# A change to a kernel

A Trainium2 kernel in raw Bass. Each change is traced through the code before it is run; then its result is given, and at the end why.

## The inputs

From the reference program:

~~~python
D_MODEL = 1024
BATCH = 1
SEQ = 256
DEPTH = 1
HEAD_DIM_A = 64
N_HEADS_A = 8
WIDTH_A = N_HEADS_A * HEAD_DIM_A
DILATED_BRANCHES = ((128, 1), (512, 4), (2048, 16))
N_HEADS_B = 8
QK_NOPE_DIM = 64
QK_ROPE_DIM = 32
V_HEAD_DIM = 64
QK_HEAD_DIM_B = QK_NOPE_DIM + QK_ROPE_DIM
Q_LORA_RANK = 768
KV_LORA_RANK = 256
WIDTH_B = N_HEADS_B * V_HEAD_DIM
ROPE_THETA = 10000.0
MIX_WIDTH = WIDTH_A + WIDTH_B
D_FF = 4 * D_MODEL
REL_BUCKETS = 32
REL_MAX_DIST = 2048
Q_BLOCK = 128
EPS = 1e-6
IN_SPLITS = (WIDTH_A, WIDTH_A, WIDTH_A, Q_LORA_RANK, KV_LORA_RANK, QK_ROPE_DIM)
IN_WIDTH = sum(IN_SPLITS)
DEPTH_2 = 2
PLE_DIM = 256
N_HEADS = 16
HEAD_DIM = 64
ATT_DIM = N_HEADS * HEAD_DIM
NSA_KV_HEADS = 4
NSA_KV_DIM = NSA_KV_HEADS * HEAD_DIM
CMP_BLOCK = 32
CMP_STRIDE = 16
CMP_HIDDEN = 256
SEL_BLOCK = 64
SEL_TOPN = 16
WINDOW = 512
NSA_Q_BLOCK = 64
NSA_PROJ = ATT_DIM + 6 * NSA_KV_DIM + 3 * N_HEADS
MOBA_KV_HEADS = 4
MOBA_KV_DIM = MOBA_KV_HEADS * HEAD_DIM
MOBA_BLOCK = 256
def setup_inputs(seed=0):
    out = dict(first_inputs(seed))
    for name, value in second_inputs(seed + 1).items():
        if name != "x":
            out[name + "_2"] = value
    return out
def setup_inputs(seed=0):
    import zlib
    import numpy as np
    out = dict(_drawn_inputs(seed))
    spreads = {}
    factors = {'qnorm_a_g': 4.199,
     'knorm_a_g': 4.011,
     'cq_norm_g': 5.852,
     'ckv_norm_g': 3.437,
     'qnorm_b_g': 3.586,
     'knorm_b_g': 3.232,
     'ln_ple_2': 5.016,
     'a_q_norm_2': 6.274,
     'a_k_norm_2': 4.851,
     'a_ck_pos_2': 7.173,
     'kv_norm_2': 3.31,
     'k_norm_shared_2': 5.31,
     'b_q_norm_2': 5.324,
     'moe_b_group_2': 6.15,
     'moe_b_expert_2': 3.996}
    for name, (base, spread) in spreads.items():
        noise = np.random.default_rng([zlib.crc32(name.encode()), seed]).standard_normal(out[name].shape)
        drawn = base * np.exp(spread * noise) if base else spread * noise
        out[name] = jnp.asarray(drawn.astype(out[name].dtype))
    for name, factor in factors.items():
        out[name] = (out[name] * factor).astype(out[name].dtype)
    return out
~~~

## The kernel

This version passes the check below. Parts that the changes do not touch are left out, as marked.

~~~python
import math
import numpy as np
TOKENS, TILES, P = 256, 2, 128
D_MODEL, KB = 1024, 8
HEADS_A, DIM_A = 8, 64
Q_RANK, KV_RANK, NOPE, ROPE = 768, 256, 64, 32
DIM_B = NOPE + ROPE
IN_WIDTH = 3 * HEADS_A * DIM_A + Q_RANK + KV_RANK + ROPE
NSA_WIDTH = 1024 + 6 * 256 + 48
HEADS, KV_HEADS, DIM = 16, 4, 64
N_CMP, CMP_PAD = 15, 16
EXPERTS, GROUPS, PER_GROUP = 32, 4, 8
# ... lines 13 to 19 stand in the diff
for _name, _width in (("ident", 128), ("dist", SPAN), ("causal", SPAN), ("cmp_bias", 512), ("cmp_valid", 128),
# ... lines 21 to 32 left out
    def put(name, value, rows=P):
        at, width = TABLE[name]
# ... lines 35 to 42 left out
    end = np.arange(CMP_PAD) * 16 + 31
# ... lines 44 to 52 left out
    count = ((d <= 128).astype(int) + (d % 4 == 0) + (d % 16 == 0)) * real
# ... lines 54 to 61 left out
def build_program(nc, a, out):
# ... lines 63 to 69 left out
    def sb(name, shape, dt=F32):
        return ctx.enter_context(nc.sbuf_tensor(name, shape, dt))
    def sem(name):
# ... lines 73 to 86 stand in the diff
    table = sb("table", [P, TABLE_WIDTH])
    stat = sb("stat", [P, 1400])
# ... lines 89 to 99 stand in the diff
        return table[0:n, at:at + width]
    ident = const("ident")
    proj = arena[:, 0:2 * 2624].rearrange("p (t n) -> p t n", t=TILES)
# ... lines 103 to 109 stand in the diff
    ple_gate = arena[:, 2048:4096].rearrange("p (t n) -> p t n", t=TILES)
    ple_tmp = arena[:, 4096:6144].rearrange("p (t n) -> p t n", t=TILES)
    token_weight = arena[:, 0:EXPERTS * TOKENS].rearrange("p (e n) -> p e n", e=EXPERTS)
    gains = {}
    for name in ("norm_mix_g", "norm_ffn_g", "ln_mix0", "ln_ffn0", "ln_ple0", "kv_norm", "ln_mix1", "ln_ffn1",
                 "ln_ple1"):
        gains[name] = sb(f"gain_{name}", [P, KB])
    gain_cq, gain_ckv = sb("gain_cq", [P, 6]), sb("gain_ckv", [P, 2])
# ... lines 118 to 126 left out
    embed = sb("embed", [P, 2, TILES, 256])
# ... lines 128 to 158 left out
    cw_dram = nc.dram_tensor("cw_dram", [2, EXPERTS, TOKENS], F32).ap()
    x_loaded, table_loaded, small_loaded, stored = (
        sem(n) for n in ("x_loaded", "table_loaded", "small_loaded", "stored"))
# ... lines 162 to 167 stand in the diff
    squares_summed, roots_taken, rows_scaled = sem("squares_summed"), sem("roots_taken"), sem("rows_scaled")
    turned, act_turned, dve_turned = sem("turned"), sem("act_turned"), sem("dve_turned")
    lin_made, act_took, dve_took = sem("lin_made"), sem("act_took"), sem("dve_took")
    squared, sums_ready, scale_ready = sem("squared"), sem("sums_ready"), sem("scale_ready")
    dve_step, pool_step, mix_step = sem("dve_step"), sem("pool_step"), sem("mix_step")
    bias_row_made, bias_row_ready = sem("bias_row_made"), sem("bias_row_ready")
    gains_scaled = sem("gains_scaled")
    pos_turned, pos_ready = sem("pos_turned"), sem("pos_ready")
    toep_spread, toep_ready = sem("toep_spread"), sem("toep_ready")
# ... lines 177 to 181 left out
    OPEN = 2
# ... lines 183 to 185 left out
        sem(n) for n in ("c_scores", "c_scored", "c_shifted", "c_exped", "c_probs", "c_turned", "cT_ready",
                         "c_values", "c_taken"))
    doubled, cmp_turned, blocks_made, cmp_hid_made, gelu_done = (
        sem(n) for n in ("doubled", "cmp_turned", "blocks_made", "cmp_hid_made", "gelu_done"))
    cmp_out_made, cmp_rows_ready, kc_turned, kcT_ready, gates_ready = (
        sem(n) for n in ("cmp_out_made", "cmp_rows_ready", "kc_turned", "kcT_ready", "gates_ready"))
    blocks_cleared = sem("blocks_cleared")
    acc_cleared = sem("acc_cleared")
    logits_made, shifted, exped, cw_ready, cw_turned, cwT_ready, cw_stored, cw_spread = (
        sem(n) for n in ("logits_made", "shifted", "exped", "cw_ready", "cw_turned", "cwT_ready", "cw_stored",
                         "cw_spread"))
    hid_made, bent, hid_scaled, hid_high, hid_ready, down_made, units_added = (
# ... lines 198 to 236 stand in the diff
    def turn(source, k, dests):
# ... lines 238 to 246 stand in the diff
    stat_at = [0]
# ... lines 248 to 251 left out
        roots.append(dict(m=len(roots), sum=v[0], root=v[1], mean=v[2], tmp=v[3], first=v[4], scale=v[5], dim=dim))
        return roots[-1]
    norms = []
    def norm(sources):
        n = dict(m=len(norms), parts=[(s, d, w, root(TILES, w)) for s, d, w in sources],
                 sums=sum(len(x["parts"]) for x in norms) * TILES,
                 scaled=sum(len(x["parts"]) for x in norms) * TILES)
# ... lines 259 to 313 stand in the diff
    mix_steps = [0]
    def heads(view, n, d):
        return view.rearrange("p t (h d) -> p t h d", d=d)
    def scales(r, lo, n):
        return r["scale"].rearrange("p (t h) -> p t h", t=TILES)[:, :, lo:lo + n]
    def attention(times, dim, operands, cores, mix_at, mix_per_core):
# ... lines 320 to 323 left out
        per = dict(staged=len(operands), front_turned=len(operands),
# ... lines 325 to 332 left out
        return dict(src=src, scale=scale, stage=stage, dest=dest, n=n, banks=banks, gain=gain, engine=engine)
# ... lines 334 to 352 left out
        dict(kT=kT2, shared=True, v=nvw, bias="alibi", gate=2, add=True)], 0, [3, 3])
# ... lines 354 to 363 left out
    for name, src in (("norm_ffn_g", a["norm_ffn_g"]),
                      ("ln_mix0", a["ln_mix_2"][0]), ("ln_ffn0", a["ln_ffn_2"][0]), ("ln_ple0", a["ln_ple_2"][0]),
                      ("kv_norm", a["kv_norm_2"]), ("ln_mix1", a["ln_mix_2"][1]), ("ln_ffn1", a["ln_ffn_2"][1]),
                      ("ln_ple1", a["ln_ple_2"][1])):
# ... lines 368 to 370 left out
    for i, src in enumerate((a["qnorm_a_g"], a["knorm_a_g"], a["a_q_norm_2"][0], a["a_k_norm_2"][0, 0],
                             a["a_k_norm_2"][0, 1], a["a_k_norm_2"][0, 2], a["b_q_norm_2"][0],
                             a["k_norm_shared_2"])):
# ... lines 374 to 392 left out
        for i, (src, dest, width, r) in enumerate(n["parts"]):
# ... lines 394 to 406 left out
    def dve_root(dve, r, signal=None):
# ... lines 408 to 413 left out
        last = nc.vector.tensor_tensor(r["scale"], r["first"], r["tmp"], ALU.mult)
        if signal is None:
            dve_link(dve, last)
        else:
            last.then_inc(signal, 1)
    def dve_norm(dve, n):
        for i, (src, dest, _, r) in enumerate(n["parts"]):
            dve_root(dve, r)
            for t in range(TILES):
                nc.vector.tensor_scalar(dest[:, t, :], src[:, t, :], r["scale"][:, t:t + 1], None,
                                        ALU.mult).then_inc(rows_scaled, 1)
# ... lines 425 to 432 stand in the diff
                    mm = nc.tensor.transpose(bank[:, b, kk * 256 + t * P:kk * 256 + (t + 1) * P],
                                             j["view"][:, t, j["j"] + kk, :], ident)
# ... lines 435 to 489 stand in the diff
            if n:
                eng.wait_ge(took_sem(engine), n)
    def pool_attention(pool, s):
        b, n_op = s["base"], len(s["operands"])
        with pool.Fori(0, s["times"]) as i:
            for o, x in enumerate(s["operands"]):
                pool.wait_ge(front_turned, b["front_turned"] + i * n_op)
                for t in range(TILES):
                    last = nc.gpsimd.tensor_tensor(
# ... lines 499 to 512 left out
                            mm = nc.tensor.matmul(to, x["stage"][:, t, r, :], ident, start=True, stop=True)
                        else:
                            mm = nc.tensor.transpose(to, x["stage"][:, t, r, :], ident)
# ... lines 516 to 596 left out
                last = nc.vector.tensor_scalar(to, src, x["gain"], None, ALU.mult)
# ... lines 598 to 638 left out
                    nc.vector.tensor_tensor(share4, share4, gates[:, :, ds(i * 4, 4), core["gate"]],
                                            ALU.mult).then_inc(mix_step, 1)
# ... lines 641 to 712 left out
        place_of, uses = unit_slot(u)
        per_stage = (UNITS - place_of + RAW - 1) // RAW
        return sum(per_stage * in_width(q) // 64 for q in range(s)) + uses * in_width(s) // 64
    def down_landed_at(s, u):
        place_of, uses = unit_slot(u)
        return 16 * (s * ((UNITS - place_of + RAW - 1) // RAW) + uses)
    def sp_units(sp, s):
        if s == 0:
            w_in = [a["w_ff1"].rearrange("(p k) (u n) -> p u k n", k=KB, n=P)]
            w_down = a["w_ff2"].rearrange("(u p) n -> p u n", p=P)
        else:
            w_in = [a[w][s - 1].rearrange("e (p k) f -> p e k f", k=KB) for w in ("moe_w_gate_2", "moe_w_up_2")]
            w_down = a["moe_w_down_2"][s - 1].rearrange("e p n -> p e n")
        def load_in(at, u):
            for q, w in enumerate(w_in):
                sp.dma_start(raw[:, at, q * 1024:(q + 1) * 1024].rearrange("p (k n) -> p k n", k=KB),
                             w[:, u]).then_inc(in_landed[at], 16)
# ... lines 730 to 745 stand in the diff
                load_in(u, i * RAW + (u + RAW))
                sp.wait_ge(down_split, OPEN + UNITS * s + u + i * RAW)
                load_down((u + 2) % RAW, i * RAW + (u + 2))
        for u in (27, 28):
            sp.wait_ge(in_split, UNITS * s + u + 1)
            load_in(u % RAW, u + RAW)
            sp.wait_ge(down_split, OPEN + UNITS * s + u)
            load_down((u + 2) % RAW, u + 2)
        sp.wait_ge(down_split, OPEN + UNITS * s + 29)
# ... lines 755 to 803 left out
        def step(u, i=0, last=UNITS):
# ... lines 805 to 830 left out
        def step(u, i=0):
# ... lines 832 to 876 left out
        src = cw_dram[layer].rearrange("e n -> (e n)")
# ... lines 878 to 951 left out
    def pe_moe_and_ple(pe, layer):
# ... lines 953 to 967 left out
        wait_turned(pe, t_ple[layer])
        pe_linear(pe, l_gate[layer])
    def act_moe_and_ple(act, layer):
        act_norm(act, n_moe[layer])
        take_turn(act, t_moe[layer], "act")
        act_split_rows(act, t_moe[layer], layer + 1)
# ... lines 974 to 979 stand in the diff
        take_linear(act, l_embed[layer], "act")
        take_turn(act, t_ple[layer], "act")
        take_linear(act, l_gate[layer], "act")
        act.wait_ge(ple_done, 2 * (layer + 1))
    def dve_moe_and_ple(dve, layer):
# ... lines 985 to 987 left out
# ... lines 988 to 998 stand in the diff
            nc.vector.tensor_tensor(ple_tmp[:, t], ple_gate[:, t], ple_y[:, t], ALU.mult).then_inc(gated, 1)
# ... lines 1000 to 1002 left out
# ... lines 1003 to 1018 stand in the diff
            sp.dma_start(h[:, t, :], a["x"][0, t * P:(t + 1) * P, :]).then_inc(x_loaded, 16)
        for n in range(unit_at[0]):
# ... lines 1021 to 1044 left out
        for dest, src in small:
# ... lines 1046 to 1096 left out
    def _(pe):
# ... lines 1098 to 1137 left out
        wait_turned(pe, t_nsa)
        pe_linear(pe, l_nsa)
        wait_took(pe, l_nsa)
        for i in range(2):
            pe.wait_ge(doubled, i + 1)
            for gr in range(4):
                for t in range(TILES):
                    mm = nc.tensor.transpose(
                        bank[:, 2 * i + gr // 2, (gr % 2) * 256 + t * P:(gr % 2) * 256 + (t + 1) * P],
# ... lines 1147 to 1159 stand in the diff
            pe.wait_ge(gelu_done, i + 1)
            for gr in range(4):
                for c in range(2):
                    mm = nc.tensor.matmul(bank[0:CMP_PAD, 6 + i, gr * 64:(gr + 1) * 64],
                                          cmp_hid[:, i, c, gr * CMP_PAD:(gr + 1) * CMP_PAD], cmp_w2[:, i, c, :],
                                          start=c == 0, stop=c == 1)
            mm.then_inc(cmp_out_made, 1)
        pe.wait_ge(cmp_rows_ready, 1)
        for gr in range(4):
            mm = nc.tensor.transpose(bank[0:64, 4, gr * CMP_PAD:(gr + 1) * CMP_PAD], cmp_kv[:, 0, gr, :],
# ... lines 1170 to 1191 left out
    def _(act):
        def squares(dest, src, last=False):
# ... lines 1194 to 1197 left out
        act.dma_start(gains["norm_mix_g"][:, :], a["norm_mix_g"].rearrange("(p k) -> p k", k=KB),
                      allow_slow_non_contiguous=True).then_inc(table_loaded, 16)
# ... lines 1200 to 1205 stand in the diff
        act.wait_ge(angle_ready, 1)
# ... lines 1207 to 1211 left out
        wait_took(act, l_in)
        act_norm(act, n_lat)
# ... lines 1214 to 1219 stand in the diff
        take_linear(act, l_ukv, "act")
        wait_took(act, l_uq + l_ukv)
        act.wait_ge(sums_ready, 1)
# ... lines 1223 to 1228 left out
        act.wait_ge(sums_ready, 3)
        act_root(act, r_bq)
# ... lines 1231 to 1237 stand in the diff
        act_split_rows(act, t_ffn, 0)
        act_first_units(act, 0)
# ... lines 1240 to 1245 stand in the diff
        for t in range(TILES):
            squares(work[:, t * 1024:(t + 1) * 1024], proj[:, t, 0:1024])
        for t in range(TILES):
            for q, c0 in enumerate((1536, 2048)):
                squares(work[:, 2048 + q * 512 + t * 256:2304 + q * 512 + t * 256], proj[:, t, c0:c0 + 256],
                        last=t == 1 and q == 1)
        nc.scalar.activation(gates[:, :, :, :].rearrange("p t h b -> p t (h b)"), proj[:, :, 2560:2608],
                             ACT.Sigmoid).then_inc(gates_ready, 1)
        for i in range(2):
            act.wait_ge(cmp_hid_made, i + 1)
            nc.scalar.activation(cmp_hid[:, i].rearrange("p c n -> p (c n)"), bank[:, 4 + i, 0:128],
                                 ACT.Gelu_apprx_tanh).then_inc(gelu_done, 1)
        act.wait_ge(sums_ready, 4)
        act_root(act, r_nsa)
# ... lines 1260 to 1269 stand in the diff
        wait_took(act, l_kv + l_q)
        for t in range(TILES):
            squares(work[:, t * 1024:(t + 1) * 1024], moba_q[:, t, :])
        for t in range(TILES):
            squares(work[:, 2048 + t * 256:2304 + t * 256], moba_kv[:, t, 0:256], last=t == 1)
# ... lines 1275 to 1281 stand in the diff
    def _(dve):
# ... lines 1283 to 1287 left out
        dve.sem_inc(c_scored, OPEN)
# ... lines 1289 to 1294 stand in the diff
        wait_small(dve)
# ... lines 1296 to 1304 left out
        for t in range(TILES):
            last = v.tensor_scalar(rope[:, 0, t], const("inv_freq"), posf[:, t:t + 1], None, ALU.mult)
# ... lines 1307 to 1314 left out
        for src, part_of, dest in ((0, p1, 2), (2, p2, 3), (3, p3, 2)):
# ... lines 1316 to 1322 left out
        wait_took(dve, l_in)
        dve_norm(dve, n_lat)
# ... lines 1325 to 1330 stand in the diff
        take_linear(dve, l_ukv, "dve")
        dve_root(dve, r_a, scale_ready)
        dve.wait_ge(squared, 4)
        v.tensor_reduce(r_bq["sum"], work[:, 0:1536].rearrange("p (h d) -> p h d", d=96), AX.X,
                        ALU.add).then_inc(sums_ready, 1)
        v.tensor_reduce(stat[:, 1390:1392], work[:, 2560:2624].rearrange("p (h d) -> p h d", d=32), AX.X, ALU.add)
        link(v.tensor_reduce(r_bk["sum"], work[:, 1536:2560].rearrange("p (h d) -> p h d", d=64), AX.X, ALU.add))
        v.tensor_tensor(r_bk["sum"].rearrange("p (t h) -> p t h", t=TILES),
                        r_bk["sum"].rearrange("p (t h) -> p t h", t=TILES),
                        stat[:, 1390:1392].unsqueeze(2).to_broadcast([P, TILES, 8]), ALU.add).then_inc(sums_ready, 1)
        dve_root(dve, r_bq, scale_ready)
        dve_root(dve, r_bk, scale_ready)
# ... lines 1343 to 1348 stand in the diff
        dve_norm(dve, n_ffn)
        take_turn(dve, t_ffn, "dve")
        dve_split_rows(dve, 0)
        dve_first_units(dve, 0)
# ... lines 1353 to 1358 stand in the diff
        r3 = r_nsa["sum"].rearrange("p (t h) -> p t h", t=TILES)
        v.tensor_reduce(r3[:, :, 0:16], work[:, 0:2048].rearrange("p (t h d) -> p t h d", t=TILES, d=64), AX.X, ALU.add)
        for q in range(2):
            last = v.tensor_reduce(r3[:, :, 16 + 4 * q:20 + 4 * q],
                                   work[:, 2048 + q * 512:2560 + q * 512].rearrange("p (t h d) -> p t h d", t=TILES,
                                                                                    d=64), AX.X, ALU.add)
        last.then_inc(sums_ready, 1)
        dve.wait_ge(blocks_cleared, 1)
        for i in range(2):
# ... lines 1368 to 1370 left out
            for gr in range(4):
                for half in range(2):
# ... lines 1373 to 1375 left out
                    last = v.tensor_tensor(blocks[lo:lo + 64, :, gr, 0:N_CMP], src,
# ... lines 1377 to 1384 left out
        v.tensor_reduce(r_kc["sum"], cmp_sq[:, :, :], AX.X, ALU.add).then_inc(sums_ready, 1)
# ... lines 1386 to 1388 left out
        dve.wait_ge(kc_turned, 1)
# ... lines 1390 to 1400 stand in the diff
        dve.wait_ge(squared, 6)
        r3 = r_moba["sum"].rearrange("p (t h) -> p t h", t=TILES)
        v.tensor_reduce(r3[:, :, 0:16], work[:, 0:2048].rearrange("p (t h d) -> p t h d", t=TILES, d=64), AX.X, ALU.add)
        v.tensor_reduce(r3[:, :, 16:20], work[:, 2048:2560].rearrange("p (t h d) -> p t h d", t=TILES, d=64), AX.X,
# ... lines 1405 to 1410 stand in the diff
        dve_moe_and_ple(dve, 1)
# ... lines 1412 to 1436 left out
~~~

## The check

Each version is built for the chip and then run in the instruction-level simulator with its race detector on. The run must end, and the outputs must be finite and agree with the reference within bounds. A version can fail by a data race, a semaphore race, a deadlock, NaN or inf, wrong values, a read of memory that it has not written, or a refusal by the build. The simulator fills memory that was never written with NaN and refuses most reads of bytes that still belong to an earlier tile.

## Change 1, to the kernel above

~~~diff
--- before.py
+++ after.py
@@ -13,7 +13,7 @@
 SPAN = 384
 MASKED = -1e30
 EPS = 1e-6
-SLOTS, SLOT = 4, 4096
+SLOTS, SLOT, PAIRS = 8, 1024, 4
 UNITS, RAW, UNIT = 32, 3, 3072
 TABLE = {}
 _at = 0
@@ -73,14 +73,15 @@
         return ctx.enter_context(nc.semaphore(name))
     bank = ctx.enter_context(nc.psum_tensor("bank", [P, 8, 512], F32))
     region = -(-nc.sbuf_base // 32) * 32
-    ring = sb("ring", [P, SLOTS, SLOT])
+    ring = sb("ring", [P, SLOTS * SLOT + PAIRS * 2 * SLOT])
+    mix_at = -(-nc.sbuf_base // 32) * 32
     mix = sb("mix", [P, TILES, D_MODEL])
     toep = sb("toep", [P, HEADS_A, SPAN])
     h = sb("h", [P, TILES, D_MODEL])
     rows = sb("rows", [P, TILES, D_MODEL])
     second_at = -(-nc.sbuf_base // 32) * 32
     second = sb("second", [P, 2048])
-    turned_x = sb("turned_x", [P, KB, TOKENS])
+    x_high = sb("x_high", [P, KB, TOKENS], F32R)
     arena = sb("arena", [P, 8320])
     work_at = -(-nc.sbuf_base // 32) * 32
     work = sb("work", [P, 3072])
@@ -89,11 +90,17 @@
     zeros = sb("zeros", [P, 512])
     junk = sb("junk", [P, 768])
     eps = sb("eps", [P, 1])
-    raw = ring[:, :, :].rearrange("p s n -> p (s n)")[:, 0:RAW * UNIT].rearrange("p (s n) -> p s n", s=RAW)
+    raw = ring[:, 0:RAW * UNIT].rearrange("p (s n) -> p s n", s=RAW)
+    weight_parts = nc.alloc_sbuf_tensor_at("weight_parts", [P, PAIRS, 2, SLOT], F32R,
+                                           offset=region + SLOTS * SLOT * 4)
     parts = nc.alloc_sbuf_tensor_at("parts", [P, 2, 2, UNIT], F32R, offset=region + RAW * UNIT * 4)
-    x_high = nc.alloc_sbuf_tensor_at("x_high", [P, KB, TOKENS], F32R, offset=second_at)
+    turned_x = second[:, :].rearrange("p (k n) -> p k n", k=KB)
     x_low = nc.alloc_sbuf_tensor_at("x_low", [P, KB, TOKENS], F32R, offset=work_at + 4096)
     hid_parts = nc.alloc_sbuf_tensor_at("hid_parts", [P, 2, 2, TOKENS], F32R, offset=work_at)
+    embed_high = nc.alloc_sbuf_tensor_at("embed_high", [P, 2, TOKENS], F32R, offset=second_at)
+    embed_low = nc.alloc_sbuf_tensor_at("embed_low", [P, 2, TOKENS], F32R, offset=second_at + 2048)
+    kv_high = nc.alloc_sbuf_tensor_at("kv_high", [P, KB, TOKENS], F32R, offset=second_at)
+    kv_low = nc.alloc_sbuf_tensor_at("kv_low", [P, KB, TOKENS], F32R, offset=mix_at)
     HIGH, LOW = 0, 1
     def const(name, n=P):
         at, width = TABLE[name]
@@ -103,7 +110,6 @@
     qb = arena[:, 5248:6784].rearrange("p (t n) -> p t n", t=TILES)
     kb = arena[:, 6784:8320].rearrange("p (t n) -> p t n", t=TILES)
     kvb = second[:, :].rearrange("p (t n) -> p t n", t=TILES)
-    second_x = second[:, :].rearrange("p (k n) -> p k n", k=KB)
     moba_q = arena[:, 0:2048].rearrange("p (t n) -> p t n", t=TILES)
     moba_kv = arena[:, 2048:3072].rearrange("p (t n) -> p t n", t=TILES)
     ple_y = arena[:, 0:2048].rearrange("p (t n) -> p t n", t=TILES)
@@ -162,6 +168,7 @@
     landed = [sem(f"landed{i}") for i in range(SLOTS)]
     in_landed = [sem(f"in_landed{i}") for i in range(RAW)]
     down_landed = [sem(f"down_landed{i}") for i in range(RAW)]
+    weights_high, weights_split = sem("weights_high"), sem("weights_split")
     x_split, x_high_made = sem("x_split"), sem("x_high_made")
     in_high, in_split, down_high, down_split = (sem(n) for n in ("in_high", "in_split", "down_high", "down_split"))
     cleared = sem("cleared")
@@ -198,39 +205,75 @@
         sem(n) for n in ("hid_made", "bent", "hid_scaled", "hid_high", "hid_ready", "down_made", "units_added"))
     weighted = sem("weighted")
     gated, ple_done = sem("gated"), sem("ple_done")
-    chunks, freed, place, start_at, unit_at = [], [], [], [0], []
-    def slot(n):
-        if n == len(place):
-            place.append((n - start_at[0]) % SLOTS)
-        return ring[:, place[n], :]
-    def wait_landed(eng, n):
-        eng.wait_ge(landed[place[n]], 16 * place[:n + 1].count(place[n]))
+    chunks = []
+    last_user = [None] * SLOTS
+    uses = [0] * SLOTS
+    next_place = [0]
+    splits = []
+    unit_at = []
+    unit_waits = []
+    def chunk(view_of, src, n_places, user):
+        at = next_place[0]
+        places = list(range(at, at + n_places))
+        next_place[0] = (at + n_places) % SLOTS
+        waits = []
+        for q in places:
+            if last_user[q] is not None and last_user[q] not in waits:
+                waits.append(last_user[q])
+            last_user[q] = user
+        uses[at] += 1
+        view = view_of(ring[:, at * SLOT:(at + n_places) * SLOT])
+        chunks.append(dict(view=view, src=src, waits=waits, landed=(landed[at], 16 * uses[at])))
+        return chunks[-1]
     def units():
+        stage = len(unit_at)
         unit_at.append(len(chunks))
-        start_at[0] = len(chunks)
+        per = UNIT // SLOT
+        waits = [[u for u in last_user[per * q:per * (q + 1)] if u] for q in range(RAW)]
+        waits[RAW - 1].append((lin_made, splits[-1]["made"]))
+        unit_waits.append(waits)
+        for q in range(SLOTS):
+            last_user[q] = (down_split, OPEN + UNITS * (stage + 1))
+        next_place[0] = 0
     lins = []
+    made = [0]
     took = {"act": 0, "dve": 0}
     def took_sem(engine):
         return act_took if engine == "act" else dve_took
-    def linear(name, w, k, n_cols, operand, dest, kind, step=512):
+    def linear(w, k, n_cols, operand, dest, kind):
         jobs = []
-        for c0 in range(0, n_cols, step):
-            width = min(step, n_cols - c0)
-            n = len(chunks)
-            src = w.rearrange("(p k) n -> p k n", k=k)[:, :, c0:c0 + width]
-            view = slot(n)[:, 0:k * width].rearrange("p (k n) -> p k n", k=k)
-            chunks.append((view, src))
-            for s0 in range(0, width, 512):
-                sw = min(512, width - s0)
-                for t in range(TILES):
-                    engine = "dve" if kind == "add" or (kind == "copy" and t == 1) else "act"
-                    job = dict(m=len(lins), chunk=n, view=view[:, :, s0:s0 + sw], k=k, width=sw, t=t, operand=operand,
-                               dest=dest[:, t, c0 + s0:c0 + s0 + sw], kind=kind, engine=engine, first=not jobs)
-                    took[engine] += 1
-                    job["took"] = took[engine]
-                    lins.append(job)
-                    jobs.append(job)
-            freed.append((lin_made, len(lins)))
+        wide = [512] * (n_cols // 512)
+        if n_cols % 512:
+            rest = n_cols % 512 + (wide.pop() if n_cols % 512 < 256 else 0)
+            wide += [rest] if rest <= 512 else [rest // 2, rest - rest // 2]
+        c0 = 0
+        for width in wide:
+            group = []
+            for t in range(TILES):
+                engine = "dve" if kind == "add" or (kind == "copy" and t == 1) else "act"
+                took[engine] += 1
+                group.append(dict(m=len(lins), width=width, t=t, operand=operand, dest=dest[:, t, c0:c0 + width],
+                                  kind=kind, engine=engine, took=took[engine]))
+                lins.append(group[-1])
+            numbers = []
+            for kp in range(0, k, 2):
+                number = len(splits)
+                c = chunk(lambda x: x[:, 0:2 * width].rearrange("p (k n) -> p k n", k=2),
+                          w.rearrange("(p k) n -> p k n", k=k)[:, kp:kp + 2, c0:c0 + width], 1,
+                          (weights_split, number + 1))
+                splits.append(dict(chunk=c, width=width, made=made[0] + TILES, stage=len(unit_at)))
+                numbers.append(number)
+                for t, job in enumerate(group):
+                    job["made"] = made[0] + t + 1
+                made[0] += TILES
+            for job in group:
+                job["splits"] = numbers
+            jobs += group
+            c0 += width
+        return run(jobs)
+    def run(jobs):
+        for job in jobs:
+            job["end"] = jobs[-1]["splits"][-1]
         return jobs
     turns = []
     turn_took = {"act": 0, "dve": 0}
@@ -238,9 +281,12 @@
         jobs = []
         view = source.rearrange("p t (c k) -> p t k c", k=k)
         for j in range(0, k, 2):
-            engine = ("act", "dve")[len(turns) % 2]
-            turn_took[engine] += 1
-            jobs.append(dict(m=len(turns), j=j, view=view, dests=dests, engine=engine, took=turn_took[engine]))
+            engines = ("act", "dve") if len(dests[0]) == 3 else (("act", "dve")[len(turns) % 2],)
+            counts = {}
+            for engine in engines:
+                turn_took[engine] += 1
+                counts[engine] = turn_took[engine]
+            jobs.append(dict(m=len(turns), j=j, view=view, dests=dests, counts=counts))
             turns.append(jobs[-1])
         return jobs
     roots = []
@@ -259,55 +305,56 @@
         norms.append(n)
         return n
     n_mix = norm([(h, rows, D_MODEL)])
-    t_mix = turn(rows, KB, [(turned_x, gains["norm_mix_g"])])
-    l_in = linear("in", a["w_in"], KB, IN_WIDTH, turned_x, proj, "copy")
-    c_rows = rows
+    t_mix = turn(rows, KB, [(x_high, gains["norm_mix_g"], x_low)])
+    x_parts = (x_high, x_low)
+    l_in = linear(a["w_in"], KB, IN_WIDTH, x_parts, proj, "copy")
     n_lat = norm([(proj[:, :, 1536:2304], rows[:, :, 0:Q_RANK], Q_RANK),
                   (proj[:, :, 2304:2560], rows[:, :, Q_RANK:Q_RANK + KV_RANK], KV_RANK)])
-    t_cq = turn(rows[:, :, 0:Q_RANK], 6, [(turned_x[:, 0:6, :], gain_cq)])
-    t_ckv = turn(rows[:, :, Q_RANK:Q_RANK + KV_RANK], 2, [(turned_x[:, 6:8, :], gain_ckv)])
-    l_uq = linear("uq", a["w_uq"], 6, Q_RANK, turned_x[:, 0:6, :], qb, "copy")
-    l_ukv = linear("ukv", a["w_ukv"], 2, 1024, turned_x[:, 6:8, :], kvb, "copy", step=1024)
+    t_cq = turn(rows[:, :, 0:Q_RANK], 6, [(x_high[:, 0:6, :], gain_cq, x_low[:, 0:6, :])])
+    t_ckv = turn(rows[:, :, Q_RANK:Q_RANK + KV_RANK], 2, [(x_high[:, 6:8, :], gain_ckv, x_low[:, 6:8, :])])
+    l_uq = linear(a["w_uq"], 6, Q_RANK, x_parts, qb, "copy")
+    l_ukv = linear(a["w_ukv"], 2, 1024, (x_high[:, 6:8, :], x_low[:, 6:8, :]), kvb, "copy")
+    run(l_uq + l_ukv)
     r_a = root(32, DIM_A)
     r_bq = root(16, DIM_B)
     r_bk = root(16, DIM_B)
-    t_mix1 = turn(mix, KB, [(turned_x, None)])
-    l_o = linear("o", a["w_o"], KB, D_MODEL, turned_x, h, "add")
+    t_mix1 = turn(mix, KB, [(x_high, None, x_low)])
+    l_o = linear(a["w_o"], KB, D_MODEL, x_parts, h, "add")
     n_ffn = norm([(h, rows, D_MODEL)])
     t_ffn = turn(rows, KB, [(turned_x, gains["norm_ffn_g"])])
     units()
     n_nsa = norm([(h, rows, D_MODEL)])
-    t_nsa = turn(rows, KB, [(turned_x, gains["ln_mix0"])])
-    l_nsa = linear("nsa", a["a_w_in_2"][0], KB, NSA_WIDTH, turned_x, proj, "copy")
-    cmp_chunk = len(chunks)
-    for i, w in enumerate(("a_ck_w1_2", "a_cv_w1_2")):
-        chunks.append((slot(len(chunks)).rearrange("p (j n) -> p j n", j=16),
-                       a[w][0].rearrange("(j p) n -> p j n", p=P)))
-        freed.append((cmp_hid_made, i + 1))
+    t_nsa = turn(rows, KB, [(x_high, gains["ln_mix0"], x_low)])
+    l_nsa = linear(a["a_w_in_2"][0], KB, NSA_WIDTH, x_parts, proj, "copy")
+    next_place[0] = 0
+    cmp_chunks = [chunk(lambda x: x.rearrange("p (j n) -> p j n", j=16),
+                        a[w][0].rearrange("(j p) n -> p j n", p=P), 4, (cmp_hid_made, i + 1))
+                  for i, w in enumerate(("a_ck_w1_2", "a_cv_w1_2"))]
     r_nsa = root(48, DIM)
     r_kc = root(4, DIM, CMP_PAD)
-    t_mix2 = turn(mix, KB, [(turned_x, None)])
-    l_nsa_o = linear("nsa_o", a["a_w_out_2"][0], KB, D_MODEL, turned_x, h, "add")
+    t_mix2 = turn(mix, KB, [(x_high, None, x_low)])
+    l_nsa_o = linear(a["a_w_out_2"][0], KB, D_MODEL, x_parts, h, "add")
     n_moe, t_moe = [None, None], [None, None]
     n_ple, t_ple, t_embed, l_embed, l_gate = ([None, None] for _ in range(5))
     def moe_and_ple(layer):
         n_moe[layer] = norm([(h, rows, D_MODEL)])
         t_moe[layer] = turn(rows, KB, [(turned_x, gains[f"ln_ffn{layer}"])])
         units()
-        t_embed[layer] = turn(embed[:, layer], 2, [(second_x[:, 0:2, :], None)])
-        l_embed[layer] = linear("embed", a["ple_w_proj_2"][layer], 2, D_MODEL, second_x[:, 0:2, :], ple_y, "copy",
-                                step=1024)
+        t_embed[layer] = turn(embed[:, layer], 2, [(embed_high, None, embed_low)])
+        l_embed[layer] = linear(a["ple_w_proj_2"][layer], 2, D_MODEL, (embed_high, embed_low), ple_y, "copy")
         n_ple[layer] = norm([(h, rows, D_MODEL)])
-        t_ple[layer] = turn(rows, KB, [(turned_x, gains[f"ln_ple{layer}"])])
-        l_gate[layer] = linear("gate", a["ple_w_gate_2"][layer], KB, D_MODEL, turned_x, ple_gate, "gate")
+        t_ple[layer] = turn(rows, KB, [(x_high, gains[f"ln_ple{layer}"], x_low)])
+        l_gate[layer] = linear(a["ple_w_gate_2"][layer], KB, D_MODEL, x_parts, ple_gate, "gate")
+        run(l_embed[layer] + l_gate[layer])
     moe_and_ple(0)
     n_moba = norm([(h, rows, D_MODEL)])
-    t_moba = turn(rows, KB, [(turned_x, gains["ln_mix1"]), (second_x, gains["kv_norm"])])
-    l_kv = linear("kv", a["w_kv_shared_2"], KB, 512, second_x, moba_kv, "copy")
-    l_q = linear("q", a["b_w_q_2"][0], KB, D_MODEL, turned_x, moba_q, "copy")
+    t_moba = turn(rows, KB, [(x_high, gains["ln_mix1"], x_low), (kv_high, gains["kv_norm"], kv_low)])
+    l_kv = linear(a["w_kv_shared_2"], KB, 512, (kv_high, kv_low), moba_kv, "copy")
+    l_q = linear(a["b_w_q_2"][0], KB, D_MODEL, x_parts, moba_q, "copy")
+    run(l_kv + l_q)
     r_moba = root(40, DIM)
-    t_mix3 = turn(mix, KB, [(turned_x, None)])
-    l_moba_o = linear("moba_o", a["b_w_out_2"][0], KB, D_MODEL, turned_x, h, "add")
+    t_mix3 = turn(mix, KB, [(x_high, None, x_low)])
+    l_moba_o = linear(a["b_w_out_2"][0], KB, D_MODEL, x_parts, h, "add")
     moe_and_ple(1)
     assert stat_at[0] <= 1400
     attended = {n: int(n in OPENED) for n in NAMES}
@@ -425,8 +472,9 @@
     def pe_turn(pe, jobs):
         for j in jobs:
             if j["m"] >= 4:
-                before = turns[j["m"] - 4]
-                pe.wait_ge(act_turned if before["engine"] == "act" else dve_turned, before["took"])
+                before = turns[j["m"] - 4]["counts"]
+                last = "dve" if "dve" in before else "act"
+                pe.wait_ge(dve_turned if last == "dve" else act_turned, before[last])
             b = 4 + j["m"] % 4
             for kk in range(2):
                 for t in range(TILES):
@@ -435,55 +483,95 @@
             mm.then_inc(turned, 1)
     def take_turn(eng, jobs, engine):
         for j in jobs:
-            if j["engine"] != engine:
+            if engine not in j["counts"]:
                 continue
             eng.wait_ge(turned, j["m"] + 1)
             b = 4 + j["m"] % 4
-            for dest, gain in j["dests"]:
+            split = len(j["dests"][0]) == 3
+            if split and engine == "dve":
+                eng.wait_ge(act_turned, j["counts"]["act"])
+            for d in j["dests"]:
+                dest, gain = d[0], d[1]
                 if gain is None:
-                    src, to = bank[:, b, :], dest[:, j["j"]:j["j"] + 2, :].rearrange("p k n -> p (k n)")
-                    last = (nc.scalar.copy(to, src) if engine == "act" else nc.vector.tensor_copy(to, src))
+                    src = bank[:, b, :].rearrange("p (k n) -> p k n", k=2)
+                    to = dest[:, j["j"]:j["j"] + 2, :]
+                    if engine == "act":
+                        last = nc.scalar.copy(to, src)
+                    elif split:
+                        last = nc.vector.tensor_tensor(d[2][:, j["j"]:j["j"] + 2, :], src, to, ALU.subtract)
+                    else:
+                        last = nc.vector.tensor_copy(to, src)
                     continue
                 for kk in range(2):
                     k = j["j"] + kk
                     src = bank[:, b, kk * 256:kk * 256 + 256]
                     if engine == "act":
                         last = nc.scalar.activation(dest[:, k, :], src, ACT.Copy, scale=gain[:, k:k + 1])
+                    elif split:
+                        last = nc.vector.scalar_tensor_tensor(out=d[2][:, k, :], in0=src, scalar=gain[:, k:k + 1],
+                                                              in1=dest[:, k, :], op0=ALU.mult, op1=ALU.subtract)
                     else:
                         last = nc.vector.tensor_scalar(dest[:, k, :], src, gain[:, k:k + 1], None, ALU.mult)
             last.then_inc(act_turned if engine == "act" else dve_turned, 1)
     def wait_turned(eng, jobs):
         for engine, s in (("act", act_turned), ("dve", dve_turned)):
-            n = max((j["took"] for j in jobs if j["engine"] == engine), default=0)
+            n = max((j["counts"].get(engine, 0) for j in jobs), default=0)
             if n:
                 eng.wait_ge(s, n)
     def pe_linear(pe, jobs):
-        chunk = None
-        for j in jobs:
-            if j["chunk"] != chunk:
-                chunk = j["chunk"]
-                wait_landed(pe, chunk)
-            if j["m"] >= 4:
-                before = lins[j["m"] - 4]
-                pe.wait_ge(took_sem(before["engine"]), before["took"])
-            for k in range(j["k"]):
-                mm = nc.tensor.matmul(bank[:, j["m"] % 4, 0:j["width"]], j["operand"][:, k, j["t"] * P:(j["t"] + 1) * P],
-                                      j["view"][:, k, :], start=k == 0, stop=k == j["k"] - 1)
-            mm.then_inc(lin_made, 1)
+        for group in zip(jobs[0::2], jobs[1::2]):
+            for c, number in enumerate(group[0]["splits"]):
+                pe.wait_ge(weights_split, number + 1)
+                for j in group:
+                    if c == 0 and j["m"] >= 4:
+                        before = lins[j["m"] - 4]
+                        pe.wait_ge(took_sem(before["engine"]), before["took"])
+                    n = j["width"]
+                    at = (j["t"] * P, (j["t"] + 1) * P)
+                    for kk in range(2):
+                        for i, (x, w) in enumerate(((HIGH, HIGH), (HIGH, LOW), (LOW, HIGH))):
+                            mm = nc.tensor.matmul(bank[:, j["m"] % 4, 0:n], j["operand"][x][:, 2 * c + kk, at[0]:at[1]],
+                                                  weight_parts[:, number % PAIRS, w, kk * n:(kk + 1) * n],
+                                                  start=c == kk == i == 0,
+                                                  stop=c == len(j["splits"]) - 1 and kk == 1 and i == 2)
+                    mm.then_inc(lin_made, 1)
+    def split(eng, number, engine):
+        x = splits[number]
+        n = 2 * x["width"]
+        raw_weights = x["chunk"]["view"].rearrange("p k n -> p (k n)")
+        high, low = (weight_parts[:, number % PAIRS, w, 0:n] for w in (HIGH, LOW))
+        if engine == "act":
+            eng.wait_ge(*x["chunk"]["landed"])
+            if number >= PAIRS:
+                eng.wait_ge(lin_made, splits[number - PAIRS]["made"])
+            if x["stage"] and (number < PAIRS or splits[number - PAIRS]["stage"] < x["stage"]):
+                eng.wait_ge(down_made, OPEN + UNITS * x["stage"])
+            nc.scalar.copy(high, raw_weights).then_inc(weights_high, 1)
+        else:
+            eng.wait_ge(weights_high, number + 1)
+            nc.vector.tensor_tensor(low, raw_weights, high, ALU.subtract).then_inc(weights_split, 1)
+    def split_first(eng, jobs, engine):
+        first = jobs[0]["splits"][0]
+        for number in range(first, min(first + PAIRS, jobs[0]["end"] + 1)):
+            split(eng, number, engine)
     def take_linear(eng, jobs, engine):
-        for j in jobs:
-            if j["engine"] != engine:
-                continue
-            eng.wait_ge(lin_made, j["m"] + 1)
-            src = bank[:, j["m"] % 4, 0:j["width"]]
-            if j["kind"] == "add":
-                nc.vector.tensor_tensor(j["dest"], j["dest"], src, ALU.add).then_inc(dve_took, 1)
-            elif j["kind"] == "gate":
-                nc.scalar.activation(j["dest"], src, ACT.Sigmoid).then_inc(act_took, 1)
-            elif engine == "act":
-                nc.scalar.copy(j["dest"], src).then_inc(act_took, 1)
-            else:
-                nc.vector.tensor_copy(j["dest"], src).then_inc(dve_took, 1)
+        for group in zip(jobs[0::2], jobs[1::2]):
+            for number in group[0]["splits"]:
+                if number + PAIRS <= group[0]["end"]:
+                    split(eng, number + PAIRS, engine)
+            for j in group:
+                if j["engine"] != engine:
+                    continue
+                eng.wait_ge(lin_made, j["made"])
+                src = bank[:, j["m"] % 4, 0:j["width"]]
+                if j["kind"] == "add":
+                    nc.vector.tensor_tensor(j["dest"], j["dest"], src, ALU.add).then_inc(dve_took, 1)
+                elif j["kind"] == "gate":
+                    nc.scalar.activation(j["dest"], src, ACT.Sigmoid).then_inc(act_took, 1)
+                elif engine == "act":
+                    nc.scalar.copy(j["dest"], src).then_inc(act_took, 1)
+                else:
+                    nc.vector.tensor_copy(j["dest"], src).then_inc(dve_took, 1)
     def wait_took(eng, jobs):
         for engine in ("act", "dve"):
             n = max((j["took"] for j in jobs if j["engine"] == engine), default=0)
@@ -730,16 +818,13 @@
         def load_down(at, u):
             sp.dma_start(raw[:, at, 2048:3072], w_down[:, u, :]).then_inc(down_landed[at], 16)
         def free_slot(at):
-            before = [n for n in range(unit_at[s]) if place[n] == at]
-            sp.wait_ge(*freed[before[-1]])
-        free_slot(0)
-        load_in(0, 0)
-        load_down(0, 0)
-        free_slot(1)
-        load_in(1, 1)
-        load_down(1, 1)
-        free_slot(2)
-        load_in(2, 2)
+            for wait in unit_waits[s][at]:
+                sp.wait_ge(*wait)
+        for at in range(RAW):
+            free_slot(at)
+            load_in(at, at)
+            if at < RAW - 1:
+                load_down(at, at)
         with sp.Fori(0, 9) as i:
             for u in range(RAW):
                 sp.wait_ge(in_split, UNITS * s + u + 1 + i * RAW)
@@ -974,6 +1059,7 @@
         act_first_units(act, layer + 1)
         act_route(act, layer)
         act_units(act, layer + 1)
+        split_first(act, l_embed[layer], "act")
         take_turn(act, t_embed[layer], "act")
         wait_units_added(act, layer + 1)
         act_norm(act, n_ple[layer])
@@ -988,11 +1074,13 @@
         dve_first_units(dve, layer + 1)
         dve_route(dve, layer)
         dve_units(dve, layer + 1)
+        split_first(dve, l_embed[layer], "dve")
         take_turn(dve, t_embed[layer], "dve")
         wait_units_added(dve, layer + 1)
         dve_norm(dve, n_ple[layer])
         take_linear(dve, l_embed[layer], "dve")
         take_turn(dve, t_ple[layer], "dve")
+        take_linear(dve, l_gate[layer], "dve")
         wait_took(dve, l_embed[layer])
         wait_took(dve, l_gate[layer])
         for t in range(TILES):
@@ -1003,16 +1091,10 @@
         dve.wait_ge(ple_done, 2 * (layer + 1))
     block = ctx.enter_context(nc.Block())
     def sp_chunk(sp, n):
-        stage = sum(at <= n for at in unit_at)
-        before = [c for c in range(unit_at[stage - 1] if stage else 0, n) if place[c] == place[n]]
-        if before:
-            sp.wait_ge(*freed[before[-1]])
-        elif stage and place[n] < 2:
-            sp.wait_ge(down_split, OPEN + UNITS * stage)
-        elif stage:
-            sp.wait_ge(down_made, OPEN + UNITS * stage)
-        view, src = chunks[n]
-        sp.dma_start(view, src).then_inc(landed[place[n]], 16)
+        c = chunks[n]
+        for wait in c["waits"]:
+            sp.wait_ge(*wait)
+        sp.dma_start(c["view"], c["src"]).then_inc(c["landed"][0], 16)
     @block.sync
     def _(sp):
         for t in range(TILES):
@@ -1147,13 +1229,13 @@
                         rows[:, i, t * 512 + gr * P:t * 512 + (gr + 1) * P], ident)
             mm.then_inc(cmp_turned, 1)
         for i in range(2):
-            n = cmp_chunk + i
-            wait_landed(pe, n)
+            w1 = cmp_chunks[i]["view"]
+            pe.wait_ge(*cmp_chunks[i]["landed"])
             pe.wait_ge(blocks_made, i + 1)
             for c in range(2):
                 for j in range(16):
                     mm = nc.tensor.matmul(bank[:, 4 + i, c * 64:(c + 1) * 64],
-                                          slot(n)[:, j * 256 + c * P:j * 256 + (c + 1) * P],
+                                          w1[:, j, c * P:(c + 1) * P],
                                           blocks[:, j, :, :].rearrange("p g n -> p (g n)"), start=j == 0, stop=j == 15)
             mm.then_inc(cmp_hid_made, 1)
         for i in range(2):
@@ -1200,6 +1282,7 @@
         act.wait_ge(cleared, 1)
         act.wait_ge(x_loaded, 32)
         act_norm(act, n_mix)
+        split_first(act, l_in, "act")
         wait_table(act)
         take_turn(act, t_mix, "act")
         take_linear(act, l_in[:8], "act")
@@ -1214,6 +1297,7 @@
         work_a = work[:, 0:2048].rearrange("p (t n) -> p t n", t=TILES)
         for t in range(TILES):
             squares(work_a[:, t], proj[:, t, 0:1024], last=t == 1)
+        split_first(act, l_uq, "act")
         take_turn(act, t_cq, "act")
         take_turn(act, t_ckv, "act")
         take_linear(act, l_uq, "act")
@@ -1231,7 +1315,9 @@
         act_root(act, r_bk)
         act_attention(act, att_a)
         act_attention(act, att_b)
+        split_first(act, l_o, "act")
         take_turn(act, t_mix1, "act")
+        take_linear(act, l_o, "act")
         wait_took(act, l_o)
         act_norm(act, n_ffn)
         take_turn(act, t_ffn, "act")
@@ -1240,6 +1326,7 @@
         act_units(act, 0)
         wait_units_added(act, 0)
         act_norm(act, n_nsa)
+        split_first(act, l_nsa, "act")
         take_turn(act, t_nsa, "act")
         take_linear(act, l_nsa, "act")
         wait_took(act, l_nsa)
@@ -1260,10 +1347,13 @@
         act.wait_ge(sums_ready, 5)
         act_root(act, r_kc)
         act_attention(act, att_n, compressed=True)
+        split_first(act, l_nsa_o, "act")
         take_turn(act, t_mix2, "act")
+        take_linear(act, l_nsa_o, "act")
         wait_took(act, l_nsa_o)
         act_moe_and_ple(act, 0)
         act_norm(act, n_moba)
+        split_first(act, l_kv, "act")
         take_turn(act, t_moba, "act")
         take_linear(act, l_kv, "act")
         take_linear(act, l_q, "act")
@@ -1275,7 +1365,9 @@
         act.wait_ge(sums_ready, 6)
         act_root(act, r_moba)
         act_attention(act, att_m)
+        split_first(act, l_moba_o, "act")
         take_turn(act, t_mix3, "act")
+        take_linear(act, l_moba_o, "act")
         wait_took(act, l_moba_o)
         act_moe_and_ple(act, 1)
     @block.vector
@@ -1289,6 +1381,7 @@
         dve.sem_inc(down_split, OPEN)
         dve.wait_ge(x_loaded, 32)
         dve_norm(dve, n_mix)
+        split_first(dve, l_in, "dve")
         wait_table(dve)
         take_turn(dve, t_mix, "dve")
         take_linear(dve, l_in[:4], "dve")
@@ -1325,6 +1418,8 @@
         dve.wait_ge(squared, 1)
         v.tensor_reduce(r_a["sum"], work[:, 0:2048].rearrange("p (h d) -> p h d", d=64), AX.X,
                         ALU.add).then_inc(sums_ready, 1)
+        split_first(dve, l_uq, "dve")
+        dve.wait_ge(sums_ready, 1)
         take_turn(dve, t_cq, "dve")
         take_turn(dve, t_ckv, "dve")
         take_linear(dve, l_uq, "dve")
@@ -1343,6 +1438,7 @@
         dve.wait_ge(toep_ready, 32)
         dve_attention(dve, att_a)
         dve_attention(dve, att_b)
+        split_first(dve, l_o, "dve")
         take_turn(dve, t_mix1, "dve")
         take_linear(dve, l_o, "dve")
         wait_took(dve, l_o)
@@ -1353,6 +1449,7 @@
         dve_units(dve, 0)
         wait_units_added(dve, 0)
         dve_norm(dve, n_nsa)
+        split_first(dve, l_nsa, "dve")
         take_turn(dve, t_nsa, "dve")
         take_linear(dve, l_nsa, "dve")
         dve.wait_ge(squared, 5)
@@ -1390,11 +1487,13 @@
         v.tensor_scalar(kcT[:, :], bank[0:64, 4, 0:64], head_gain[:, 3:4], None, ALU.mult).then_inc(kcT_ready, 1)
         dve.wait_ge(gates_ready, 1)
         dve_attention(dve, att_n, compressed=True)
+        split_first(dve, l_nsa_o, "dve")
         take_turn(dve, t_mix2, "dve")
         take_linear(dve, l_nsa_o, "dve")
         wait_took(dve, l_nsa_o)
         dve_moe_and_ple(dve, 0)
         dve_norm(dve, n_moba)
+        split_first(dve, l_kv, "dve")
         take_turn(dve, t_moba, "dve")
         take_linear(dve, l_kv, "dve")
         take_linear(dve, l_q, "dve")
@@ -1405,6 +1504,7 @@
                         ALU.add).then_inc(sums_ready, 1)
         dve_root(dve, r_moba, scale_ready)
         dve_attention(dve, att_m)
+        split_first(dve, l_moba_o, "dve")
         take_turn(dve, t_mix3, "dve")
         take_linear(dve, l_moba_o, "dve")
         wait_took(dve, l_moba_o)
~~~

### Trace

1. Hunks in order.
- Constants: `SLOTS, SLOT, PAIRS = 8, 1024, 4`.
- Memory: flat `ring`, new `mix_at`; `x_high` gets its own bytes and `turned_x` becomes a view of `second`; new `weight_parts`, `embed_high/low`, `kv_high/low`; `second_x` goes.
- Semaphores: `weights_high`, `weights_split`, eight `landed`.
- Tracing: `chunk`, `units`, `linear`, `run` and `turn` are rewritten, and jobs are rebuilt on split operands.
- Emission: `pe_turn`, `take_turn` and `pe_linear` change; `split` and `split_first` are new; `take_linear` changes (banks 0-3 linears, 4-7 turns).
- SP: `free_slot` and `sp_chunk` use recorded waits. PE: the compression weights come from `cmp_chunks`.
- ACT and DVE: `split_first` calls, ACT `take_linear` for adds, DVE `take_linear` for gates, one `sums_ready` wait.

2. Space. Old ring: 4*4096 = 16384 floats. New: 8*1024 + 4*2*1024 = 16384 floats. `x_high` replaces `turned_x` at 2048 floats. Growth is zero. `weight_parts` covers floats 8192-16383, ending exactly where `mix` begins. `kv_low` is 2048 floats, exactly `mix`. `embed_high` and `embed_low` take 512 floats each at byte offsets 0 and 2048, without overlap.

3. Column widths. 2592 leaves 32, so one 512 is popped: 544 becomes 272, 272. 2608 gives 280, 280. 768 gives 512, 256. Two rows of K times 512 is 1024 floats, one place. All widths fit a bank, and the column sums 4*512+544 = 2592 and 4*512+560 = 2608 are complete. `l_in` still has 12 jobs, so `[:8]` and `[:4]` cut at group edges.

4. `lin_made` counts. For k=8 a group makes four splits, each adding 2. Group 0: split 0 `made`=2, split 3 `made`=8; job t=0 ends with 7, t=1 with 8. PE increments inside `for c` and `for j`, so value 7 is t=0's last matmul. The Trainium skill states that matmuls complete in program order. `start=c == kk == i == 0` is true once per job and `stop` at c=3, kk=1, i=2. The two open groups use banks m%4 and (m+1)%4, so one start flag does not clear the other's bits.

5. Do the pairs recycle safely? ACT's split 4 waits `splits[0]["made"]`=2, after both tiles read pair 0. DVE waits `weights_high` 5 before reading high and writing low; PE waits `weights_split` 5. In the middle, split 12 waits split 8's `made`, 18. The last of `l_in`, 23, waits split 19's, 40. Each semaphore has one incrementing engine.

6. Can ACT and PE block each other? In group g, ACT issues splits for g+1, which need only matmuls of group g, then evacuates g. PE at g+1 needs banks of g-1, already taken. For k=2, split g+4 needs only the matmul of g. For `l_uq + l_ukv` the splits are 0-7 relative: the first four up front, 4-7 within `l_uq`, none left for `l_ukv`. For embed plus gate: 2+8 = 10; `split_first` makes four, embed makes two, gate the last four. `run` gives both lists one `end`. The new DVE gate call supplies the low halves; without it PE would starve.

7. The sliced `l_in` is tighter. After `l_in[:4]` DVE has split 0-11. ACT in `l_in[:8]` must issue 16-19, and split 16 waits for PE on split 12, which needs DVE's next take. DVE meanwhile computes the angles, and ACT waits `angle_ready` only after its eight jobs. Does DVE wait on ACT, or on late PE work, before resuming? Its remaining take lies in omitted lines; the printed range reduction uses only DVE constants and needs no sine. No printed cycle exists, but this point stays partly open.

8. Ring places. A place's next DMA waits for its recorded `weights_split`, DVE's read; ACT's read preceded it through `weights_high`. `landed[at]` reaches 16 times uses with only one DMA in flight, so early engine increments cannot fill a wait. `l_nsa` has 24 chunks, then the compression weights take places 0-3 and 4-7 with `landed[0]` and `landed[4]`. Waits cover all four places; `l_nsa_o` then waits `cmp_hid_made` 1 or 2. View `w1[:, j, c * P:(c + 1) * P]` equals the old j*256+c*128 slice.

9. Entering units: `raw` covers 9216 floats, so its slot 2 reaches into pair 0's high half. `waits[RAW - 1].append((lin_made, splits[-1]["made"]))` is taken before slot 2 is loaded, closing that. `parts` also overlaps `weight_parts`; its writers follow a norm behind `wait_took` on the last linear, including ACT's.

10. Leaving units: places 0-7 end at float 8192, below `parts` at 9216, so `(down_split, OPEN + UNITS * (stage + 1))` covers raw reads. The first four splits of a stage have `splits[number - PAIRS]["stage"] < x["stage"]` and wait `down_made`; four numbers visit all pairs. DVE inherits this through `weights_high`.

11. Turns. On a split job ACT writes high, and DVE waits `act_turned` before reading the same bank, so no two engines read a bank at once. PE waits for DVE, last reader, before reuse. In `t_moba` both ACT destinations precede its increment. DVE's `scalar_tensor_tensor` has one PSUM input and one SBUF input, which is legal; likewise the subtract. F32R pairs meet F32R pairs in matmul.

12. Aliases. `x_low` is work floats 1024-3071. At `t_cq` DVE has just reduced `work[:, 0:2048]`; is that ordered on one engine? `dve.wait_ge(sums_ready, 1)` closes it, and `squared` 1 covers ACT's writes. ACT's next squares follow `wait_took(act, l_uq + l_ukv)`. `turned_x` in `second` is written after attention has consumed `kvb`; `embed_high` arrives after units and routing, when its readers are finished.

13. `kv_low` occupies `mix` before MoBA attention. Its previous `parts` readers ended with `down_made`, and `mix` was turned before that. Attention operands depend on `l_kv` being taken, so ordinary output writes come later. An early clear of `mix`, if the omitted pool code has one, cannot be read here. The numerical scheme high*high + high*low + low*high keeps near-fp32 accuracy.

14. Weighing: every printed count and overlap closes. The riskiest new access is raw slot 2 over pair 0, closed by the appended `lin_made` wait. The residue is hidden ordering around the sliced `l_in` and `mix`. The forecast is that the version should pass.

Verdict before the run: it passes the check (chance of passing: 75 in 100).

### Result

The version passed the check.

## Why change 1 passed

A near version deadlocked:

~~~text
DeadlockException: Deadlock detected!
simulate(): machine quiescent with 17 timeline(s) still parked — deadlock:
  Core 0: DVE waits for ACT, ACT waits for PE, PE waits for DVE.
  The program has branches, so an instruction said to be still to come may never run.
  Core 0: DVE is stuck at I-7498 (TensorTensor, kernel.py:1086): act_took (Sem134) is 20 and must be >= 22.
~~~

From that version to this one:

~~~diff
--- before.py
+++ after.py
@@ -1081,4 +1081,5 @@
         take_linear(dve, l_embed[layer], "dve")
         take_turn(dve, t_ple[layer], "dve")
+        take_linear(dve, l_gate[layer], "dve")
         wait_took(dve, l_embed[layer])
         wait_took(dve, l_gate[layer])
~~~

The easiest place to break is a list whose results only ACT takes. Both engines prepare its weights: in `split`, ACT copies high and DVE subtracts to get low. For kind "gate", every job's engine is ACT, so DVE needs `take_linear(dve, l_gate[layer], "dve")` only for the `split(eng, number + PAIRS, engine)` calls inside it.

Recount, relative to embed's first split. Embed has splits 0-1 and gate 2-9. `split_first` issues 0-3, embed's take issues 4-5, and gate's take issues 6-9. The near version lacks DVE's gate take, so lows 6-9 never appear. Gate's first group (splits 2-5) finishes. PE then waits at its second group for `weights_split`, which only DVE raises. ACT waits for `lin_made`, and DVE waits in `wait_took(dve, l_gate[layer])`.

The message's numbers fit. `act_took` is 6 from `l_in`, 2+2 from `l_uq` and `l_ukv`, 6 from `l_nsa` and 2 from embed, which makes 18. Gate should bring it to 22, and its first group stops at 20. The three-engine cycle in the message is this one, in layer 0. The rule comes from the code: each split number needs both an ACT and a DVE call before PE may read it.

On a chip. No chip run of this version is shown, and a pass in the simulator leaves that open.

The trace in hindsight. Step 6 decided it: it counted 2+8 = 10 splits, gave the last four to gate, and said "without it PE would starve", which is exactly the near version's deadlock. The count of four missing lows agrees with `act_took` 20 against 22. Step 9's wait and step 12's `sums_ready` wait match the printed code; removing either is not run. Steps 7 and 13 rested partly on left-out lines, the remaining DVE take of `l_in` and a possible early clear of `mix`. The pass settles both doubts for the simulator only.

To carry over. When an operand's preparation is shared between two engines inside the routine that also evacuates results, count each engine's preparation calls for every job list, including lists where one engine evacuates nothing.
